# A change to a kernel

A Trainium2 kernel in raw Bass. Each change is traced through the code before it is run; then its result is given, and at the end why.

## The inputs

From the reference program:

~~~python
D_MODEL = 1024
BATCH = 1
SEQ = 512
DEPTH = 1
D_MIX = D_MODEL
CONV_CH = D_MIX // 2
CONV_WIDTH = 31
FOX_HEADS = 8
FOX_HEAD_DIM = 64
FOX_WIDTH = FOX_HEADS * FOX_HEAD_DIM
Q_BLOCK = 128
N_MEM = 256
MEM_HEADS = 4
MEM_HEAD_DIM = 128
MEM_INNER = MEM_HEADS * MEM_HEAD_DIM
D_FF = 4 * D_MODEL
EPS = 1e-6
NEG_INF = -1e30
IN_COLS = 2 * CONV_CH + 3 * FOX_WIDTH + FOX_HEADS
DEPTH_2 = 2
CHUNK = 64
N_EVEN = (DEPTH_2 + 1) // 2
N_ODD = DEPTH_2 // 2
RMS_EPS = 1e-6
DIFF_HEADS = 4
DIFF_HEAD_DIM = 64
DIFF_V_DIM = 2 * DIFF_HEAD_DIM
DIFF_WIDTH = DIFF_HEADS * DIFF_V_DIM
POOL_WINDOWS = (2, 4, 8, 16)
POOL_GROUPS = len(POOL_WINDOWS)
POOL_WIDTH = D_MODEL // 2
POOL_GROUP_DIM = POOL_WIDTH // POOL_GROUPS
AB_IN_WIDTH = 3 * DIFF_WIDTH + POOL_WIDTH
AB_OUT_IN = DIFF_WIDTH + POOL_WIDTH
GLA_HEADS = 4
GLA_KEY_DIM = D_MODEL // 2
GLA_VAL_DIM = D_MODEL
GLA_HK = GLA_KEY_DIM // GLA_HEADS
GLA_HV = GLA_VAL_DIM // GLA_HEADS
GLA_GATE_RANK = 16
GLA_GATE_TEMP = 16.0
def setup_inputs(seed=0):
    out = dict(first_inputs(seed))
    for name, value in second_inputs(seed + 1).items():
        if name != "x":
            out[name + "_2"] = value
    return out
def setup_inputs(seed=0):
    import zlib
    import numpy as np
    out = dict(_drawn_inputs(seed))
    spreads = {}
    factors = {'conv_ln_b': 3.274,
     'norm_mix_2': 3.688,
     'norm_ffn_2': 3.549,
     'norm_final_2': 2.826,
     'ab_lambda_2': 8.0,
     'ab_subln_2': 8.0,
     'gla_b_gk_2': 2.965,
     'gla_norm_2': 8.0}
    for name, (base, spread) in spreads.items():
        noise = np.random.default_rng([zlib.crc32(name.encode()), seed]).standard_normal(out[name].shape)
        drawn = base * np.exp(spread * noise) if base else spread * noise
        out[name] = jnp.asarray(drawn.astype(out[name].dtype))
    for name, factor in factors.items():
        out[name] = (out[name] * factor).astype(out[name].dtype)
    return out
~~~

## The kernel

This version passes the check below. Parts that the changes do not touch are left out, as marked.

~~~python
import itertools
from contextlib import ExitStack
import concourse.bass as bass
from concourse import mybir
P = 128
D = 1024
KT = D // P
S = 512
TT = S // P
NMEM = 256
EPS = 1e-6
F32 = mybir.dt.float32
# ... lines 13 to 15 left out
ALU = mybir.AluOpType
ACT = mybir.ActivationFunctionType
AX = mybir.AxisListType
VEC_LAYOUT = [("mix_pre", 8), ("mix_post", 8), ("mem_pre", 8), ("mem_post", 8), ("memkv", 8),
              ("mlp_pre", 8), ("mlp_post", 8), ("mix2_0", 8), ("mix2_1", 8), ("ffn2_0", 8),
              ("ffn2_1", 8), ("final", 8), ("conv_w", 4 * 31), ("conv_b", 4), ("ln_g", 4),
              ("ln_b", 4), ("b_forget", 1), ("subln", 1), ("pool_scale", 4), ("b_gk", 4),
              ("gla_norm", 8), ("lam", 4), ("eps", 1), ("fsum", 8)]
VEC = {}
_at = 0
for _n, _c in VEC_LAYOUT:
    VEC[_n] = _at
    _at += _c
NVEC = _at
CONV_W = 31
PAD = CONV_W - 1
UW = S + PAD
NQ = 73
FFN_CHUNKS = 4
HALVES = (slice(0, S // 2), slice(S // 2, S))
TAIL_BANKS = (4, 5, 6, 0)
TAIL_STAT = (7, 1)
def each(stages, kind, n):
    return [(f"{p}_{kind}", n) for p in stages]
POSTS = ["o1", "o2", "m3"]
MLPS = ["m3", "f0", "f1"]
ATTS = [("fox", 32), ("mem", 16), ("dif", 32)]
FOX_S, FOX_T, FOX_O = (4, 5, 2), 0, 1
FRONT_TAPS = 34
K_BANKS = (3, 4, 1, 2)
OUT_BANKS = (3, 6, 7, 4, 0, 1, 2, 5)
OUT_FILL = 15
DIF_T, DIF_O, DIF_F = 4, (5, 6), 7
U_BANKS = (7, 6, 7, 7)
U_READ = {2: 0, 3: 1, 5: 2, 8: 3}
U_DOUBLE = 3
CK_BANKS = (5, 0, 1, 2)
Z_BANKS = (3, 4, 6, 7)
E_BANKS = (5, 2)
COUT_BANKS = (6, 7, 0, 1, 2, 3, 4, 5)
VALUES_AHEAD = 2
LOG_TILES = (0, 1, 6, 7)
TAPS = 5
OPENING = 10
MK_READ = (2, 6)
MV_READ = (10, 14)
LN_SUM = (4, 6)
LN_STAT = (5, 7)
LN_XC = 6
LN_SQ = 6
LN_RSQRT = 7
LN_NORM = 8
LN_GATE = 8
SIDE_TAPS = 8
SIDE_RING = 6
SIDE_FIRST = 8
SIDE_SECOND = 6
SIDE_ADDS = {13: 2, 14: 2, 15: 2, 16: 1, 17: 2, 18: 2, 19: 1, 20: 2}
POOL_QUADS = 7
ACT_SCALED = 6
FAMILIES = {
    "ah": each(["m1", "mm", "m2", "m3", "b", "f0", "c", "f1"], "ah", 8),
    "xsq": [("m1_xsq", 8), ("mm_xsq", 3), ("ln_sq", 4), ("m2_xsq", 8), ("m3_xsq", 8), ("b_xsq", 8),
            ("sub_sq", 4), ("f0_xsq", 8), ("c_xsq", 8), ("f1_xsq", 8), ("fin_xsq", 8)],
# ... lines 80 to 86 stand in the diff
    "hlow": each(MLPS, "hlow", 32), "yread": each(MLPS, "yread", 32), "ys": each(MLPS, "ys", 8),
    "x": each(["o1", "o2", "m3", "o3", "f0", "o4", "f1"], "x", 8),
    "ysq": each(POSTS, "ysq", 8), "ysum": each(POSTS, "ysum", 7), "yg": each(POSTS, "yg", 8),
    "ystat": each(POSTS, "ystat", 1),
    "scores": [(f"{p}_scores", n) for p, n in ATTS], "max": [(f"{p}_max", n) for p, n in ATTS],
    "exp": [(f"{p}_exp", n) for p, n in ATTS],
    "probs": [("fox_probs", 2 * (16 - ACT_SCALED)), ("mem_probs", 16), ("dif_probs", 16)],
    "trans": [("fox_trans", 32), ("mem_trans", 16), ("dif_trans", 16)],
    "tcopy": [("fox_tcopy", 32), ("mem_tcopy", 16), ("dif_tcopy", 16)],
    "pv": [("fox_pv", 16), ("mem_pv", 16), ("dif_pv", 16)],
    "high": [("mem_high", 4), ("sub_high", 4), ("gla_high", 8)],
    "low": [("u_low", 4), ("mem_low", 4), ("sub_low", 4), ("gla_low", 8)],
    "read": [("m1_ga_read", 8), ("m1_q_read", 4), ("m1_k_read", 4), ("m1_mk_read", 2),
             ("m2_q_read", 4), ("b_bq_read", 4), ("b_bk_read", 4), ("c_cq_read", 4),
             ("c_ck_read", 4), ("c_cg_read", 8)],
    "quad": [("ga_quad", 3), ("v_quad", 3), ("mv_quad", 1), ("out_quad", 3), ("mq_quad", 3), ("m3_quad", 3),
             ("bq_quad", 3), ("bv_quad", 3), ("bu_quad", 3), ("bout_quad", 3), ("f0_quad", 3), ("cq_quad", 3), ("cv0_quad", 3),
             ("cv1_quad", 3), ("cout_quad", 3), ("f1_quad", 3)],
    "v_read": [("m1_v_read", 4), ("m1_mv_read", 2), ("b_v_read", 4), ("b_u_read", 4), ("c_v_read", 8)],
    "small": [("m1_f_done", 1), ("m1_f_sum", 1), ("mm_stat", 2), ("ln_stat", 2), ("mo_half", 4), ("lam_sum", 1),
              ("sub_stat", 4), ("c_gk_done", 1), ("c_z_done", 4)],
    "prep": [("m1_wf", 1), ("m1_f_z", 2), ("lam_prod", 1), ("pool_r", 4), ("c_wgk", 1),
             ("c_gk_read", 1)],
    "spabs": [("sg_spabs", 4), ("ff_spabs", 1), ("su_spabs", 4), ("cz_spabs", 4), ("cs_spabs", 8)],
    "spexp": [("sg_spexp", 4), ("ff_spexp", 1), ("su_spexp", 4), ("cz_spexp", 4), ("cs_spexp", 8)],
    "ln1": [("sg_ln1", 4), ("ff_ln1", 1), ("su_ln1", 4), ("cz_ln1", 4), ("cs_ln1", 8)],
    "elem": [("sg_arg", 4), ("ln_xc", 4), ("ln_norm", 4), ("dif_ocopy", 4),
             ("cz_log", 4), ("cs_arg", 8)],
    "gate": [("sg_done", 4), ("su_done", 4), ("cs_done", 8)],
}
for _kind in ("ln", "rb"):
    FAMILIES[_kind] = [("m1_" + _kind, 1), ("mm_" + _kind, 2)] + each(
        ["ln", "o1y", "m2", "o2y", "m3", "m3y", "b"], _kind, 1) + [("sub_" + _kind, 4)] + each(
        ["f0", "c"], _kind, 1) + [("gla_o" + _kind, 4)] + each(["f1", "fin"], _kind, 1)
SHARED = {}
for _kind, _signals in FAMILIES.items():
    _n = 0
    for _signal, _steps in _signals:
        SHARED[_signal] = (_kind, _n)
        _n += _steps
LEVELS = [64, 32, 16, 8, 4, 2, 1]
UP0 = [2, 3, 4, 5, 0, 1, 2, 3]
UPM = [0, 1, 2, 3, 4, 5, 0, 1]
POST_T = {"m2": 4, "m3": 4, "b": 6}
POST_SQ = {"m1": (6, 7), "m2": (5, 6), "m3": (5, 6), "b": (4, 5)}
UP1 = [6, 0, 1, 2, 3, 4, 5, 6]
def build(nc, xT, memT, wstream, vecs, w_f, w_gk, gk_up, pool_w, bands, ident_d, masks_bf, gla_masks, out):
    ctx = ExitStack()
    with ctx:
        def sb(name, shape, dt=F32):
            return ctx.enter_context(nc.sbuf_tensor(name, shape, dt))
        sems = {}
        def sem(name):
            name = SHARED[name][0] if name in SHARED else name
            if name not in sems:
                sems[name] = ctx.enter_context(nc.semaphore(name))
            return sems[name]
        def nth(name, n):
            return n + SHARED[name][1] if name in SHARED else n
        X = sb("X", [P, KT, S])
        AH = sb("AH", [P, KT, S], F32R)
        AL = sb("AL", [P, KT, S], F32R)
        HH = sb("HH", [P, KT, S], F32R)
        HL = sb("HL", [P, KT, S], F32R)
# ... lines 151 to 154 left out
        MIX = sb("MIX", [P, 20, S])
        TMP = sb("TMP", [P, 8, S])
        RB = sb("RB", [P, S])
        IDENT = sb("IDENT", [P, P])
        ONES = sb("ONES", [P, P])
# ... lines 160 to 171 left out
        B = [ctx.enter_context(nc.psum_tensor(f"bank{i}", [P, S], F32)) for i in range(8)]
# ... lines 173 to 215 left out
        def _(pool):
# ... lines 217 to 220 left out
            def side_adds():
                for n in range(2, 2 * SIDE_TAPS):
# ... lines 223 to 226 left out
                    nc.gpsimd.tensor_tensor(acc, acc, side_product(n), ALU.add).then_inc(sem("side_add"), 1)
# ... lines 228 to 272 left out
        SG = MIX[:, 12:16, :]
# ... lines 274 to 283 left out
        YTAIL = Yf[:, 0:2 * S].rearrange("p (t n) -> p t n", n=S)
# ... lines 285 to 302 left out
        def _(pe):
# ... lines 304 to 377 left out
            def stat(p, cols=False, bank=7):
                pe.wait_ge(sem(f"{p}_sum"), nth(f"{p}_sum", 7 if p in POST_SQ else 6))
                mm(B[bank][:], ONES[:], SUM, start=True, stop=True).then_inc(sem(f"{p}_stat"), 1)
                if cols:
                    for t in range(TT):
                        last = mm(B[6][:, t:t + 1], SUM[:, t * P:(t + 1) * P], ONES[:, 0:1],
                                  start=True, stop=True)
                    last.then_inc(sem(f"{p}_statc"), 1)
            def post_stat(p):
                pe.wait_ge(sem(f"{p}_ysum"), nth(f"{p}_ysum", 7))
                mm(B[7][:], ONES[:], SUM, start=True, stop=False)
                pe.wait_ge(sem(f"{p}_ysq"), nth(f"{p}_ysq", 8))
                mm(B[7][:], ONES[:], TMP[:, 5, :], start=False, stop=True).then_inc(sem(f"{p}_ystat"), 1)
# ... lines 391 to 427 left out
            for _ in range(OPENING):
                mm(B[3][:, 0:P], ONES[:], ONES[:], start=True, stop=True)
# ... lines 430 to 450 left out
            for j in range(4):
                if j < 2:
                    pe.wait_ge(sem("m1_q_read"), nth("m1_q_read", j + 1))
                else:
                    pe.wait_ge(sem("mm_sum"), nth("mm_sum", 5))
                unit(B[K_BANKS[j]][:], a_high, a_low, n=U0["k"] + j)
            pe.wait_ge(sem("m1_q_read"), nth("m1_q_read", 3))
            mm(B[5][:, 0:NMEM], ONES[:], TMP[:, 4, 0:NMEM], start=True, stop=True).then_inc(sem("mm_stat"), 1)
            for t in range(2):
                last = mm(B[5][:, NMEM + t:NMEM + t + 1], TMP[:, 4, t * P:(t + 1) * P], ONES[:, 0:1],
# ... lines 461 to 513 left out
                for k in range(4):
                    if k % 2 == 0:
                        pe.wait_ge(sem(f"raw_split{k // 2}"), nth(f"raw_split{k // 2}", n // 4 + 1))
                    pe.wait_ge(sem("u_low"), nth("u_low", k + 1))
                    for j in range(3):
                        wh = WH[:, k // 2, 4 * (k % 2) + j, :]
                        wl = WL[:, k // 2, 4 * (k % 2) + j, :]
                        mm(B[OUT_BANKS[j]][:], wh, AH[:, k, :], start=(k == 0), stop=False)
                        mm(B[OUT_BANKS[j]][:], wh, AL[:, k, :], start=False, stop=False)
                        mm(B[OUT_BANKS[j]][:], wl, AH[:, k, :], start=False, stop=False)
                    yield
            filler = mem_projections()
            out_filler = out_first()
            pe.wait_ge(sem("const_in"), nth("const_in", 16 * 3))
            pe.wait_ge(sem("m1_k_read"), nth("m1_k_read", 4))
            pe.wait_ge(sem("mm_ln"), nth("mm_ln", 2))
            pe.wait_ge(sem("cum_mid"), nth("cum_mid", 1))
            pe.wait_ge(sem("cum_low"), nth("cum_low", 1))
            fox = fox_steps()
            def fox_transposes(j, half):
                if j == 0 and half == 0:
                    pe.wait_ge(sem("m1_v_read"), nth("m1_v_read", 4))
                else:
                    pe.wait_ge(sem("fox_tcopy"), nth("fox_tcopy", 2 * j + half))
                if j < ACT_SCALED:
                    pe.wait_ge(sem("fox_scaled"), nth("fox_scaled", 2 * j + half + 1))
                else:
                    pe.wait_ge(sem("fox_probs"), nth("fox_probs", 2 * (j - ACT_SCALED) + half + 1))
                for kb in range(fox[j][2] // P):
                    last = nc.tensor.transpose(B[FOX_T][:, kb * P:(kb + 1) * P], FP[half][:, j % 3, kb * P:(kb + 1) * P], IDENT[:])
                last.then_inc(sem("fox_trans"), 1)
            for i in range(len(fox) + 3):
                if i < len(fox):
                    p, qt, kl = fox[i]
                    if i == 1:
                        pe.wait_ge(sem("m1_v_read"), nth("m1_v_read", 3))
                    if i:
                        pe.wait_ge(sem("fox_exp"), nth("fox_exp", 2 * i - 1))
                    banks = [B[FOX_S[(2 * i + half) % 3]] for half in range(2)]
                    for half in range(2):
                        r = slice(64 * half, 64 * half + 64)
                        mm(banks[half][:, 0:kl], Q[r, p, qt * P:(qt + 1) * P], K[r, p, 0:kl], start=True, stop=False)
                    for half in range(2):
                        mm(banks[half][:, 0:kl], BF[0:72, 3 + 2 * p + half, :], CUM3[:, 0:kl], start=False, stop=False)
                        mm(banks[half][:, kl - P:kl], BF[:, 0, :], BF[:, 1, :], start=False, stop=True).then_inc(sem("fox_scores"), 1)
                j = i - 2
                if 0 <= j < len(fox):
                    fox_transposes(j, 0)
                if i >= OUT_FILL:
                    next(out_filler, None)
                else:
                    next(filler, None)
                if 0 <= j < len(fox):
                    fox_transposes(j, 1)
                j = i - 3
                if 0 <= j < len(fox):
                    p, qt, kl = fox[j]
                    if j % 4 == 0 and p:
                        pe.wait_ge(sem("fox_low"), nth("fox_low", p))
                    pe.wait_ge(sem("fox_tcopy"), nth("fox_tcopy", 2 * j + 2))
                    for kb in range(kl // P):
                        for half in range(2):
                            h = 2 * p + half
                            last = mm(B[FOX_O][64 * half:64 * half + 64, qt * P:(qt + 1) * P], V[:, kb, h * 64:(h + 1) * 64],
# ... lines 578 to 587 stand in the diff
            def quad_then_units(name, count, h, l, ready, read, banks=(0, 1, 2, 3, 4, 5, 0, 1)):
                quad(U0[name], [B[b] for b in banks[0:4]], h, l, f"{name}_quad", ready)
                for j in range(4, count):
                    if banks[j] in banks[:j]:
                        pe.wait_ge(sem(read), nth(read, banks.index(banks[j]) + 1))
                    unit(B[banks[j]][:], h, l, n=U0[name] + j)
            for _ in out_filler:
                pass
            n = U0["out"]
            for k in range(KT):
                u, kk = k // 2, k % 2
                if kk == 0:
                    pe.wait_ge(sem(f"raw_split{u}"), nth(f"raw_split{u}", n // 4 + 1))
                if k >= 4:
                    pe.wait_ge(sem("fox_low"), nth("fox_low", k - 3))
                for j in ((3,) if k < 4 else (0, 1, 2, 3)):
                    o = B[OUT_BANKS[j]][:]
                    wh = WH[:, u, 4 * kk + j, :]
                    wl = WL[:, u, 4 * kk + j, :]
                    h, l = (AH[:, k, :], AL[:, k, :]) if k < 4 else (HH[:, k, :], HL[:, k, :])
                    mm(o, wh, h, start=(k == 0), stop=False)
                    mm(o, wh, l, start=False, stop=False)
                    last = mm(o, wl, h, start=False, stop=(k == KT - 1))
                    if k == KT - 1 and j < 3:
                        last.then_inc(sem("out_quad"), 1)
                if kk == 1:
                    last.then_inc(sem("unit_done"), 1)
            for j in range(4, 8):
                if OUT_BANKS[j] in OUT_BANKS[:j]:
                    pe.wait_ge(sem("o1_yg"), nth("o1_yg", OUT_BANKS.index(OUT_BANKS[j]) + 1))
                unit(B[OUT_BANKS[j]][:], lambda k: AH[:, k, :] if k < 4 else HH[:, k, :],
                     lambda k: AL[:, k, :] if k < 4 else HL[:, k, :], n=n + j)
            post_stat("o1")
            quad(U0["mq"], B[0:4], a_high, a_low, "mq_quad", tiles_ready("m2_al"), None, tiles_ready("m2_ah"), lambda: stat("m2"))
            def q_ready(i):
                if i < 3:
                    pe.wait_ge(sem("m2_q_read"), nth("m2_q_read", (1, 2, 4)[i]))
            attention("mem", lambda st, s, bank: mm(bank[:, 0:NMEM], Q[:, st[0], st[1] * P:(st[1] + 1) * P],
                                                    MK[:, st[0], :], start=True, stop=True),
                      lambda h, kb: MV[:, kb, h * P:(h + 1) * P],
                      lambda h, qt, bank: bank[:, qt * P:(qt + 1) * P], q_ready)
            for j in range(4):
                s = j
                pe.wait_ge(sem(f"raw_split{s}"), nth(f"raw_split{s}", U0["mo"] // 4 + 1))
                for half in range(2):
                    t = 2 * j + half
                    if t >= 4:
                        pe.wait_ge(sem("o2_yg"), nth("o2_yg", t - 3))
                    for k in range(4):
                        if t == 0:
                            pe.wait_ge(sem("mem_low"), nth("mem_low", k + 1))
                        kk = 4 * half + k
                        mm(B[t % 4][:], WH[:, s, kk, :], HH[:, k, :], start=(k == 0), stop=False)
                        mm(B[t % 4][:], WH[:, s, kk, :], HL[:, k, :], start=False, stop=False)
                        last = mm(B[t % 4][:], WL[:, s, kk, :], HH[:, k, :], start=False, stop=(k == 3))
                    last.then_inc(sem("mo_half" if half == 0 else "unit_done"), 1)
            post_stat("o2")
            def unit_half(bank, h, l, slot, c, done):
                for k in range(KT):
                    mm(bank[:, c], WH[:, slot, k, :], h(k)[:, c], start=(k == 0), stop=False)
                    mm(bank[:, c], WH[:, slot, k, :], l(k)[:, c], start=False, stop=False)
                    last = mm(bank[:, c], WL[:, slot, k, :], h(k)[:, c], start=False, stop=(k == KT - 1))
                last.then_inc(sem(done), 1)
            def fin_stat(half):
                pe.wait_ge(sem("tail_sum"), nth("tail_sum", half + 1))
                mm(B[TAIL_STAT[half]][:, HALVES[half]], ONES[:], SUM[:, HALVES[half]], start=True, stop=True).then_inc(sem("tail_stat"), 1)
            def mlp(p, name, before=None, up=UP0, xbanks=(0, 1, 2, 3, 4, 5), tail=False):
                def bank_read(j):
                    pe.wait_ge(sem(before), nth(before, xbanks.index(up[j]) + 1))
                def chunk(i, first, halved=False):
                    q0 = U0[name] // 4
                    if first:
                        quad(U0[name], [B[b] for b in up[0:4]], a_high, a_low, f"{p}_quad", tiles_ready(f"{p}_al"),
                             bank_read if before else None, tiles_ready(f"{p}_ah") if p == "m3" else None)
# ... lines 662 to 694 left out
            mlp("m3", "mlp", up=UPM)
            post_stat("m3")
# ... lines 697 to 710 left out
            mm(B[6][:, 0:2], ONES[0:64, :], ST[0:64, 8:10], start=True, stop=True).then_inc(sem("lam_sum"), 1)
# ... lines 712 to 752 left out
            def head_stat(h):
                pe.wait_ge(sem("sub_sq"), nth("sub_sq", h + 1))
                pe.wait_ge(sem("dif_ocopy"), nth("dif_ocopy", h + 1))
                mm(B[DIF_O[h % 2]][:], ONES[:], Y[:, 4, :], start=True, stop=True).then_inc(sem("sub_stat"), 1)
# ... lines 757 to 812 left out
            mlp("f0", "ffn0", "o3_x")
# ... lines 814 to 933 left out
            for h in range(4):
# ... lines 935 to 970 left out
                mm(B[5][:], ONES[:], GT[:, 2, :], start=True, stop=True).then_inc(sem("gla_ostat"), 1)
# ... lines 972 to 992 left out
            mlp("f1", "ffn1", "o4_x", UP1, COUT_BANKS, tail=True)
            fin_stat(1)
        @block.scalar
        def _(act):
# ... lines 997 to 1066 left out
            for t in range(KT):
# ... lines 1068 to 1075 left out
                if t >= 3:
                    act.wait_ge(sem("m1_sum"), nth("m1_sum", t - 2))
# ... lines 1078 to 1089 left out
            def gate_log(j):
                act.wait_ge(sem("m1_ga_read"), nth("m1_ga_read", j + 1 if j < 2 else j + 3))
                softplus_of_minus_abs(TMP[:, 4 + j % 2, :], SG[:, j, :], "sg", j)
            def gate_exp(j):
                act.wait_ge(sem("sg_arg"), nth("sg_arg", j + 1))
                nc.scalar.activation(SG[:, j, :], SG[:, j, :], ACT.Exp).then_inc(sem("sg_done"), 1)
# ... lines 1096 to 1124 left out
            def side_taps(first, last):
                for n in range(first, last):
# ... lines 1127 to 1131 left out
                    nc.scalar.activation(side_product(n), U[:, c, j:j + S], ACT.Copy,
                                         scale=vec("conv_w", c * CONV_W + j)).then_inc(sem("side_tap"), 1)
            act.wait_ge(sem("mm_sum"), nth("mm_sum", 5))
# ... lines 1135 to 1150 left out
            def conv_tail(i):
                if i == LN_SQ:
                    for c in range(4):
                        act.wait_ge(sem("ln_xc"), nth("ln_xc", c + 1))
                        nc.scalar.activation(Y[:, c, :], SG[:, c, :], ACT.Square).then_inc(sem("ln_sq"), 1)
                if i == LN_RSQRT:
                    rsqrt(B[7][:], B[7][:], 4 * P, "ln", ("ln_stat", 2))
# ... lines 1158 to 1166 left out
                if 0 <= c < 4:
                    act.wait_ge(sem("ln_aff"), nth("ln_aff", c + 1))
                    softplus_of_minus_abs(Y[:, c, :], SG[:, c, :], "su", c)
# ... lines 1170 to 1224 left out
            normed_post("m2", "mem_pre", x_tiles("o1_x"))
            rsqrt(RB[:], B[7][:], D, "m2", ("m2_stat", 1))
# ... lines 1227 to 1230 left out
            normed_post("m3", "mlp_pre", x_tiles("o2_x"))
# ... lines 1232 to 1258 left out
            mlp("m3", "mlp", "mlp_post", UPM)
# ... lines 1260 to 1290 left out
            def head_high(h):
                act.wait_ge(sem("sub_o"), nth("sub_o", h + 1))
                nc.scalar.activation(HH[:, 4 + h, :], SG[:, h, :], ACT.Copy).then_inc(sem("sub_high"), 1)
# ... lines 1294 to 1320 left out
            normed("f0", "ffn2_0", x_tiles("o3_x"))
            mlp("f0", "ffn0")
# ... lines 1323 to 1407 left out
            normed("f1", "ffn2_1", x_tiles("o4_x"))
            mlp("f1", "ffn1", banks=UP1)
# ... lines 1410 to 1429 left out
        def _(dve):
            v = nc.vector
            count = {}
            def done(ins, name):
                count[name] = count.get(name, 0) + 1
                return count[name]
            def own(ins, name):
                dve.wait_ge(sem(name), nth(name, done(ins, name)))
# ... lines 1438 to 1441 left out
            def square_sum(p, t):
                if t == 3:
                    dve.wait_ge(sem(f"{p}_xsq"), nth(f"{p}_xsq", 4))
                    own(v.tensor_tensor(Y[:, 0:2, :], Y[:, 0:2, :], Y[:, 2:4, :], ALU.add).then_inc(sem(f"{p}_sum"), 1), f"{p}_sum")
                    done(v.tensor_tensor(SUM, Y[:, 0, :], Y[:, 1, :], ALU.add).then_inc(sem(f"{p}_sum"), 1), f"{p}_sum")
                elif t > 3:
                    dve.wait_ge(sem(f"{p}_xsq"), nth(f"{p}_xsq", t + 1))
                    dve.wait_ge(sem(f"{p}_sum"), nth(f"{p}_sum", t - 2))
                    own(v.tensor_tensor(SUM, SUM, Y[:, t, :], ALU.add).then_inc(sem(f"{p}_sum"), 1), f"{p}_sum")
            def read_rows(first, j, bank, name, dst, scale=1.0, rb=RB[:], in_quad=None):
# ... lines 1452 to 1455 left out
                if scale == 1.0:
                    ins = v.tensor_tensor(dst, bank, rb, ALU.mult)
                else:
                    ins = v.scalar_tensor_tensor(out=dst, in0=bank, scalar=scale, in1=rb, op0=ALU.mult, op1=ALU.mult)
# ... lines 1460 to 1471 left out
            def probabilities(p, i):
# ... lines 1473 to 1477 left out
                own(v.reciprocal(SUMI[:, n % 8:n % 8 + subs], SUMI[:, n % 8:n % 8 + subs]).then_inc(sem("dve_step"), 1), "dve_step")
# ... lines 1479 to 1481 left out
                else:
                    p1 = TMP[:, (i % 3) * subs + 1, 0:kl]
                    own(v.tensor_scalar(p1, p1, SUMI[:, n % 8 + 1:n % 8 + 2], ST[:, 12:13], ALU.mult, ALU.mult).then_inc(sem(f"{p}_recip"), 1), f"{p}_recip")
                    done(v.scalar_tensor_tensor(out=p0, in0=p0, scalar=SUMI[:, n % 8:n % 8 + 1], in1=p1,
                                                op0=ALU.mult, op1=ALU.subtract).then_inc(sem(f"{p}_probs"), 1), f"{p}_probs")
            def attention(p, each=None):
                a = ATT[p]
                for i in range(len(a["steps"]) + 1):
# ... lines 1490 to 1493 left out
                    if each:
                        each(i)
# ... lines 1496 to 1501 left out
            done(v.memset(ONES[:], 1.0).then_inc(sem("ones"), 1), "ones")
            done(v.memset(GT[:, 1, :], 0.0).then_inc(sem("gk_clear"), 1), "gk_clear")
            own(v.memset(WF[:], 0.0).then_inc(sem("dve_step"), 1), "dve_step")
            dve.wait_ge(sem("vec_in"), nth("vec_in", 16))
            def first_square(t):
                dve.wait_ge(sem("m1_xsq"), nth("m1_xsq", t + 1))
                own(v.tensor_tensor(SUM, SUM, B[POST_SQ["m1"][t % 2]][:], ALU.add).then_inc(sem("m1_sum"), 1), "m1_sum")
# ... lines 1509 to 1515 left out
            own(v.tensor_tensor(WF[:, :, 0:8], TMP[:, 7, 0:64].rearrange("p (k n) -> p k n", n=8),
                                vec("mix_pre", 0, KT).unsqueeze(2).to_broadcast([P, KT, 8]), ALU.mult).then_inc(sem("m1_wf"), 1), "m1_wf")
            done(v.memset(U[:, :, 0:PAD], 0.0).then_inc(sem("dve_step"), 1), "dve_step")
            dve.wait_ge(sem("m1_rb"), nth("m1_rb", 1))
            def conv_taps():
                for c in range(0, 4, 2):
                    own_taps = list(range(CONV_W)) if c == 0 else [0] + list(range(1 + SIDE_TAPS, CONV_W - 1)) + ["side", CONV_W - 1]
                    for j in own_taps:
                        for cc in (c, c + 1):
                            acc = B[6 + cc % 2][:]
                            if count.get("conv", 0) >= 2:
                                dve.wait_ge(sem("conv"), nth("conv", count["conv"] - 1))
                            if j == "side":
                                dve.wait_ge(sem("side_add"), nth("side_add", 2 * SIDE_TAPS - 2))
                                done(v.tensor_tensor(acc, side_sum(cc % 2), acc, ALU.add).then_inc(sem("conv"), 1), "conv")
                                yield
                                continue
                            w = vec("conv_w", cc * CONV_W + j)
                            if j == 0:
                                ins = v.tensor_scalar(acc, U[:, cc, 0:S], w, vec("conv_b", cc), ALU.mult, ALU.add)
                            else:
                                ins = v.scalar_tensor_tensor(out=SG[:, cc, :] if j == CONV_W - 1 else acc, in0=U[:, cc, j:j + S],
                                                             scalar=w, in1=acc, op0=ALU.mult, op1=ALU.add)
                            done(ins.then_inc(sem("conv"), 1), "conv")
                            yield
            taps = conv_taps()
            def conv(n):
# ... lines 1543 to 1546 left out
            def gate_arg(j):
                dve.wait_ge(sem("sg_ln1"), nth("sg_ln1", j + 1))
                done(sigmoid_arg(SG[:, j, :], SG[:, j, :], TMP[:, 4 + j % 2, :]).then_inc(sem("sg_arg"), 1), "sg_arg")
            def value_scaled(j):
# ... lines 1551 to 1556 left out
                own(v.tensor_tensor(o, o, RB[:], ALU.mult).then_inc(sem("dve_step"), 1), "dve_step")
            def gated(j):
                p = (2, 3, 6, 7)[j]
                dve.wait_ge(sem("sg_done"), nth("sg_done", j + 1))
                done(v.tensor_tensor(U[:, j, PAD:UW], B[p if p < 4 else p - 6][:], SG[:, j, :], ALU.mult).then_inc(sem("m1_ga_read"), 1), "m1_ga_read")
            read_ga(0, SG[:, 0, :])
            read_ga(1, SG[:, 1, :])
            value_scaled(0)
            value_scaled(1)
            gate_arg(0)
            gate_arg(1)
            gated(0)
            gated(1)
            dve.wait_ge(sem("m1_ga_read"), nth("m1_ga_read", 4))
            dve.wait_ge(sem("m1_rc"), nth("m1_rc", 1))
            conv(2)
            read_ga(4, SG[:, 2, :])
            conv(4)
            gate_arg(2)
            read_ga(5, SG[:, 3, :])
            conv(4)
            gate_arg(3)
            for j in (2, 3):
                value_scaled(j)
                conv(4)
                gated(j)
                if j == 2:
                    dve.wait_ge(sem("m1_f_done"), nth("m1_f_done", 1))
                    own(v.tensor_tensor(TMP[:, 7, :], B[2][:], RB[:], ALU.mult).then_inc(sem("m1_f_z"), 1), "m1_f_z")
            dve.wait_ge(sem("m1_ga_read"), nth("m1_ga_read", 8))
            conv(4)
            done(v.memset(CUM3[:], 0.0).then_inc(sem("dve_step"), 1), "dve_step")
            for t in range(KT):
                dve.wait_ge(sem("mm_ah"), nth("mm_ah", t + 1))
                dve.wait_ge(sem("mm_copy"), nth("mm_copy", 2 * (t // 2) + 2))
                done(v.tensor_tensor(ML[:, t, :], mem_bank(t), f32(MH[:, t, :]), ALU.subtract).then_inc(sem("mm_al"), 1), "mm_al")
                if t in (3, 5):
                    conv(2)
            def mem_sum():
                dve.wait_ge(sem("mm_xsq"), nth("mm_xsq", 2))
                own(v.tensor_tensor(B[1][:], TMP[:, 0, :], B[1][:], ALU.add).then_inc(sem("mm_sum"), 1), "mm_sum")
                dve.wait_ge(sem("mm_xsq"), nth("mm_xsq", 3))
                own(v.tensor_tensor(TMP[:, 1, :], TMP[:, 1, :], B[2][:], ALU.add).then_inc(sem("mm_sum"), 1), "mm_sum")
                own(v.tensor_tensor(TMP[:, 0, 0:NMEM], TMP[:, 1, NMEM:S], B[1][:, NMEM:S], ALU.add).then_inc(sem("mm_sum"), 1), "mm_sum")
                own(v.tensor_tensor(B[1][:, 0:NMEM], TMP[:, 1, 0:NMEM], B[1][:, 0:NMEM], ALU.add).then_inc(sem("mm_sum"), 1), "mm_sum")
                done(v.tensor_tensor(TMP[:, 4, 0:NMEM], TMP[:, 0, 0:NMEM], B[1][:, 0:NMEM], ALU.add).then_inc(sem("mm_sum"), 1), "mm_sum")
            for j in range(4):
                read_rows(U0["q"], j, B[(3 + j) % 6][:], "m1_q_read", Q[:, j, :], scale=64 ** -0.5)
                if j == 0:
                    dve.wait_ge(sem("m1_f_sum"), nth("m1_f_sum", 1))
                    own(v.tensor_scalar(TMP[0:8, 7, :], B[0][0:8, :], vec("b_forget", parts=8), None, ALU.add).then_inc(sem("m1_f_z"), 1), "m1_f_z")
                    mem_sum()
                if j == 1:
                    dve.wait_ge(sem("ff_ln1"), nth("ff_ln1", 1))
                    own(sigmoid_arg(TMP[0:8, 7, :], TMP[0:8, 7, :], TMP[0:8, 6, :]).then_inc(sem("dve_step"), 1), "dve_step")
                    own(v.tensor_tensor_scan(out=CUM, data0=ONES[0:8, 0:1].to_broadcast([8, S]), data1=TMP[0:8, 7, :],
                                             initial=0.0, op0=ALU.mult, op1=ALU.subtract).then_inc(sem("cum"), 1), "cum")
                if j == 2:
                    dve.wait_ge(sem("cum_high"), nth("cum_high", 1))
                    done(v.tensor_tensor(TMP[0:8, 7, :], CUM, CUM3[0:8, :], ALU.subtract).then_inc(sem("cum_rest"), 1), "cum_rest")
                if j == 3:
                    dve.wait_ge(sem("cum_mid0"), nth("cum_mid0", 1))
                    done(v.tensor_tensor(CUM3[64:72, :], TMP[0:8, 7, :], CMID[:], ALU.subtract).then_inc(sem("cum_low"), 1), "cum_low")
                conv(6 if j < 3 else 2)
            for j in range(4):
                read_rows(U0["k"], j, B[K_BANKS[j]][:], "m1_k_read", K[:, j, :])
                conv(1 if j < 2 else 5 if j == 2 else 0)
            conv(FRONT_TAPS)
            def read_mk(j):
                dve.wait_ge(sem("mm_rb"), nth("mm_rb", 1))
                dve.wait_ge(sem("side_add"), nth("side_add", 2 * SIDE_TAPS - 2))
                dve.wait_ge(sem("unit_done"), nth("unit_done", U0["mk"] + 2 * j + 2))
# ... lines 1629 to 1639 stand in the diff
                    done(v.tensor_tensor(TMP[:, 3, :], Y[:, 0, :], Y[:, 1, :], ALU.add).then_inc(sem("ln_sum"), 1), "ln_sum")
            def conv_norm(i):
                c = 2 * (i - LN_NORM)
                if 0 <= c < 4:
                    dve.wait_ge(sem("ln_rb"), nth("ln_rb", 1))
                    for cc in (c, c + 1):
                        done(v.tensor_tensor(SG[:, cc, :], SG[:, cc, :], B[7][:], ALU.mult).then_inc(sem("ln_norm"), 1), "ln_norm")
                    for cc in (c, c + 1):
                        dve.wait_ge(sem("ln_norm"), nth("ln_norm", cc + 1))
                        done(v.tensor_scalar(SG[:, cc, :], SG[:, cc, :], vec("ln_g", cc), vec("ln_b", cc),
                                             ALU.mult, ALU.add).then_inc(sem("ln_aff"), 1), "ln_aff")
            def conv_gate(i):
                c = i - LN_GATE - 1
                if 0 <= c < 4:
                    dve.wait_ge(sem("su_ln1"), nth("su_ln1", c + 1))
                    done(sigmoid_arg(Y[:, c, :], SG[:, c, :], Y[:, c, :]).then_inc(sem("su_arg"), 1), "su_arg")
                c = i - LN_GATE - 3
                if 0 <= c < 4:
                    dve.wait_ge(sem("su_done"), nth("su_done", c + 1))
                    u = B[6 + c % 2][:]
                    own(v.tensor_tensor(u, SG[:, c, :], u, ALU.mult).then_inc(sem("u_done"), 1), "u_done")
                    own(v.tensor_scalar(AH[:, c, :], u, 1.0, 1.0, ALU.mult, ALU.mult).then_inc(sem("u_high"), 1), "u_high")
                    done(v.tensor_tensor(AL[:, c, :], u, f32(AH[:, c, :]), ALU.subtract).then_inc(sem("u_low"), 1), "u_low")
            def fox_split(m):
                dve.wait_ge(sem("fox_high"), nth("fox_high", m + 1))
                done(v.tensor_tensor(HL[:, 4 + m, :], B[FOX_O][:], f32(HH[:, 4 + m, :]),
                                     ALU.subtract).then_inc(sem("fox_low"), 1), "fox_low")
            fox = fox_steps()
            for i in range(len(fox) + 4):
                if i < len(fox):
                    for half in range(2):
                        n = 2 * i + half
                        dve.wait_ge(sem("fox_scores"), nth("fox_scores", n + 1))
                        if n >= 8:
                            dve.wait_ge(sem("fox_exp"), nth("fox_exp", n - 7))
                        done(v.tensor_reduce(MAXI[:, n % 8:n % 8 + 1], B[FOX_S[n % 3]][:, 0:fox[i][2]],
                                             AX.X, ALU.max, negate=True).then_inc(sem("fox_max"), 1), "fox_max")
                if i >= 7 and i % 4 == 3:
                    fox_split((i - 7) // 4)
                if i == LN_XC:
                    dve.wait_ge(sem("ln_stat"), nth("ln_stat", 1))
                    for c in range(4):
                        done(v.scalar_tensor_tensor(out=SG[:, c, :], in0=B[7][:], scalar=-1.0 / (4 * P), in1=SG[:, c, :],
                                                    op0=ALU.mult, op1=ALU.add).then_inc(sem("ln_xc"), 1), "ln_xc")
                conv(TAPS - 3)
                if i in MK_READ:
                    read_mk(MK_READ.index(i))
                if i < ACT_SCALED:
                    n = 2 * i % 8
                    dve.wait_ge(sem("fox_exp"), nth("fox_exp", 2 * i + 2))
                    done(v.reciprocal(SUMI[:, n:n + 2], SUMI[:, n:n + 2]).then_inc(sem("fox_recip"), 1), "fox_recip")
                conv(3)
                if ACT_SCALED < i <= len(fox):
                    j = i - 1
                    n = 2 * j % 8
                    dve.wait_ge(sem("fox_exp"), nth("fox_exp", 2 * j + 2))
                    own(v.reciprocal(SUMI[:, n:n + 2], SUMI[:, n:n + 2]).then_inc(sem("dve_step"), 1), "dve_step")
                    for half in range(2):
                        p0 = FP[half][:, j % 3, 0:fox[j][2]]
                        done(v.tensor_scalar(p0, p0, SUMI[:, n + half:n + half + 1], None, ALU.mult).then_inc(sem("fox_probs"), 1), "fox_probs")
                conv_norm(i)
                conv_gate(i)
                conv_tail(i)
# ... lines 1703 to 1709 left out
            def y_sum(p):
                for t in range(KT - 1):
                    dve.wait_ge(sem(f"{p}_ysq"), nth(f"{p}_ysq", t + 1))
                    if t == 0:
                        own(v.tensor_copy(SUM, TMP[:, 4, :]).then_inc(sem(f"{p}_ysum"), 1), f"{p}_ysum")
                    else:
                        own(v.tensor_tensor(SUM, SUM, TMP[:, 4 + t % 2, :], ALU.add).then_inc(sem(f"{p}_ysum"), 1), f"{p}_ysum")
            def x_update(p, q, gain):
                o = B[POST_T[q]][:]
                def scaled(t):
                    return done(v.tensor_tensor(o, Y[:, t, :], B[7][:], ALU.mult).then_inc(sem("dve_step"), 1), "dve_step")
                def add_square(t):
                    dve.wait_ge(sem(f"{q}_xsq"), nth(f"{q}_xsq", t + 1))
                    own(v.tensor_tensor(SUM, SUM, B[POST_SQ[q][t % 2]][:], ALU.add).then_inc(sem(f"{q}_sum"), 1), f"{q}_sum")
                dve.wait_ge(sem(f"{p}y_rb"), nth(f"{p}y_rb", 1))
                n = scaled(0)
                for t in range(KT):
                    dve.wait_ge(sem("dve_step"), nth("dve_step", n))
                    done(v.tensor_tensor(X[:, t, :], X[:, t, :], o, ALU.add).then_inc(sem(f"{p}_x"), 1), f"{p}_x")
# ... lines 1729 to 1736 left out
            x_update("o1", "m2", "mem_pre")
# ... lines 1738 to 1744 left out
            x_update("o2", "m3", "mlp_pre")
            def tail_x(p, n):
# ... lines 1747 to 1752 left out
                own(v.tensor_tensor(o, Y[:, t, c], o, ALU.add).then_inc(sem("tail_step"), 1), "tail_step")
                own(v.tensor_tensor(o, o, RB[:, c], ALU.mult).then_inc(sem("tail_step"), 1), "tail_step")
                done(v.tensor_tensor(X[:, t, c], X[:, t, c], o, ALU.add).then_inc(sem("tail_x"), 1), "tail_x")
            def tail_sum(half):
                c = HALVES[half]
                dve.wait_ge(sem("tail_sq"), nth("tail_sq", 2 * half + 1))
                own(v.tensor_tensor(SUM[:, c], SUM[:, c], Y[:, KT - 2, c], ALU.add).then_inc(sem("tail_step"), 1), "tail_step")
                dve.wait_ge(sem("tail_sq"), nth("tail_sq", 2 * half + 2))
                done(v.tensor_tensor(SUM[:, c], SUM[:, c], Y[:, KT - 1, c], ALU.add).then_inc(sem("tail_sum"), 1), "tail_sum")
# ... lines 1762 to 1767 left out
            def mlp(p, name, q=None, gain=None, post=False, tail=False):
                own(v.memset(Y[:], 0.0).then_inc(sem("dve_step"), 1), "dve_step")
# ... lines 1770 to 1778 left out
                def down(i):
                    for j in range(KT):
                        dve.wait_ge(sem("unit_done"), nth("unit_done", U0[name] + 16 * i + 8 + j + 1))
                        v.tensor_tensor(Y[:, j, :], Y[:, j, :], B[4 + j % 2][:],
                                        ALU.add).then_inc(sem(f"{p}_yread"), 1)
# ... lines 1784 to 1790 left out
                for j in range(KT - 2 if tail else KT):
# ... lines 1792 to 1794 left out
                    if post and j == KT - 1:
                        o = B[4 + j % 2][:]
                        v.tensor_tensor(o, Y[:, j, :], o, ALU.add).then_inc(sem(f"{p}_yread"), 1)
# ... lines 1798 to 1800 left out
                    v.tensor_tensor(Y[:, j, :], Y[:, j, :], B[4 + j % 2][:], ALU.add).then_inc(sem(f"{p}_yread"), 1)
# ... lines 1802 to 1806 left out
                    else:
                        dve.wait_ge(sem(f"{p}_ys"), nth(f"{p}_ys", n))
                        done(v.tensor_tensor(X[:, j, :], X[:, j, :], Y[:, j, :], ALU.add).then_inc(sem(f"{p}_x"), 1), f"{p}_x")
# ... lines 1810 to 1828 left out
            def add_square(p, t):
                dve.wait_ge(sem(f"{p}_ysq"), nth(f"{p}_ysq", t + 1))
                if t == 0:
                    own(v.tensor_copy(SUM, TMP[:, 4, :]).then_inc(sem(f"{p}_ysum"), 1), f"{p}_ysum")
                else:
                    own(v.tensor_tensor(SUM, SUM, TMP[:, 4 + t % 2, :], ALU.add).then_inc(sem(f"{p}_ysum"), 1), f"{p}_ysum")
            mlp("m3", "mlp", post=True)
            dve.wait_ge(sem("m3_yg"), nth("m3_yg", KT))
            x_update("m3", "b", "mix2_0")
# ... lines 1838 to 1843 left out
            done(v.tensor_scalar(ST[:, 13:14], vec("subln"), 0.8, None, ALU.mult).then_inc(sem("dve_step"), 1), "dve_step")
            dve.wait_ge(sem("lam_exp"), nth("lam_exp", 1))
            own(v.tensor_tensor(ST[:, 12:13], ST[:, 10:11], ST[:, 11:12], ALU.subtract).then_inc(sem("dve_step"), 1), "dve_step")
            own(v.tensor_scalar(ST[:, 12:13], ST[:, 12:13], 0.2, None, ALU.add).then_inc(sem("dve_step"), 1), "dve_step")
# ... lines 1848 to 1855 left out
            def head_copy(h):
                dve.wait_ge(sem("sub_sq"), nth("sub_sq", h + 1))
                done(v.tensor_copy(SG[:, h, :], B[DIF_O[h % 2]][:]).then_inc(sem("dif_ocopy"), 1), "dif_ocopy")
            def head_norm(h):
                dve.wait_ge(sem("dif_ocopy"), nth("dif_ocopy", h + 1))
                dve.wait_ge(sem("sub_rb"), nth("sub_rb", h + 1))
                done(v.scalar_tensor_tensor(out=SG[:, h, :], in0=SG[:, h, :], scalar=ST[:, 13:14], in1=B[DIF_O[h % 2]][:],
                                            op0=ALU.mult, op1=ALU.mult).then_inc(sem("sub_o"), 1), "sub_o")
            def head_split(h):
                dve.wait_ge(sem("sub_high"), nth("sub_high", h + 1))
                done(v.tensor_tensor(HL[:, 4 + h, :], SG[:, h, :], f32(HH[:, 4 + h, :]), ALU.subtract).then_inc(sem("sub_low"), 1), "sub_low")
# ... lines 1867 to 1881 left out
            def x_add(p, name, q, gain, banks=(0, 1, 2, 3, 4, 5, 0, 1)):
                for t in range(KT):
# ... lines 1884 to 1887 left out
                    done(v.tensor_tensor(X[:, t, :], X[:, t, :], B[banks[t]][:], ALU.add).then_inc(sem(f"{p}_x"), 1), f"{p}_x")
# ... lines 1889 to 1894 left out
            own(v.memset(WGK, 0.0).then_inc(sem("dve_step"), 1), "dve_step")
            done(v.tensor_tensor(WGK[:, :, 0:16], GT[:, 0, 0:128].rearrange("p (k n) -> p k n", n=16),
                                 vec("mix2_1", 0, KT).unsqueeze(2).to_broadcast([P, KT, 16]), ALU.mult).then_inc(sem("c_wgk"), 1), "c_wgk")
            x_add("o3", "bout", "f0", "ffn2_0")
            mlp("f0", "ffn0", "c", "mix2_1")
# ... lines 1900 to 1902 left out
            own(v.memset(TMP[:, 5, :], 1.0).then_inc(sem("dve_step"), 1), "dve_step")
            own(v.memset(TMP[:, 5, 0:S:P], 0.0).then_inc(sem("dve_step"), 1), "dve_step")
# ... lines 1905 to 1907 left out
            def logit(h):
                dve.wait_ge(sem("c_z_done"), nth("c_z_done", h + 1))
                done(v.tensor_scalar(BC[:, h, :], B[Z_BANKS[h]][:], vec("b_gk", h), None, ALU.add).then_inc(sem("c_z_read"), 1), "c_z_read")
            def cumulate(h):
                dve.wait_ge(sem("cz_ln1"), nth("cz_ln1", h + 1))
                own(sigmoid_arg(BC[:, h, :], BC[:, h, :], TMP[:, LOG_TILES[h], :]).then_inc(sem("cz_log"), 1), "cz_log")
                done(v.tensor_tensor_scan(out=BC[:, h, :], data0=TMP[:, 5, :], data1=BC[:, h, :], initial=0.0,
                                          op0=ALU.mult, op1=ALU.add).then_inc(sem("gla_b"), 1), "gla_b")
# ... lines 1916 to 1985 left out
            def silu_gate(j):
                dve.wait_ge(sem("cs_ln1"), nth("cs_ln1", j + 1))
                own(sigmoid_arg(GT[:, j % 2, :], Y[:, j, :], GT[:, j % 2, :]).then_inc(sem("cs_arg"), 1), "cs_arg")
# ... lines 1989 to 1994 left out
            for h in range(4):
# ... lines 1996 to 2000 left out
                own(v.tensor_copy(states[0], upd[0]).then_inc(sem("gla_st"), 1), "gla_st")
                for c in (1, 2):
                    own(v.scalar_tensor_tensor(out=states[c], in0=states[c - 1], scalar=EL[:, h, c:c + 1],
                                               in1=upd[c], op0=ALU.mult, op1=ALU.add).then_inc(sem("gla_st"), 1), "gla_st")
# ... lines 2005 to 2009 left out
                done(v.tensor_tensor(GT[:, 2, :], GT[:, 2, :], GT[:, 3, :], ALU.add).then_inc(sem("gla_ss"), 1), "gla_ss")
# ... lines 2011 to 2028 left out
            x_add("o4", "cout", "f1", "ffn2_1", COUT_BANKS)
            mlp("f1", "ffn1", "fin", tail=True)
    return nc
def kernel(**inputs):
# ... lines 2033 to 2078 left out
    put("conv_w", g["conv_w"][0].reshape(CONV_W, 4, P).transpose(2, 1, 0).reshape(P, 4 * CONV_W))
# ... lines 2080 to 2131 left out
~~~

## The check

Each version is built for the chip and then run in the instruction-level simulator with its race detector on. The run must end, and the outputs must be finite and agree with the reference within bounds. A version can fail by a data race, a semaphore race, a deadlock, NaN or inf, wrong values, a read of memory that it has not written, or a refusal by the build. The simulator fills memory that was never written with NaN and refuses most reads of bytes that still belong to an earlier tile. The race detector takes semaphore waits and drains, with what follows from them, as order. Queue order serves between TensorE's matmuls and transposes, except in the row-tile case below; on another engine it does not order a compute instruction's write after an earlier compute instruction's read, whatever the distance. It also counts as data races, when nothing orders them, two engines on one PSUM bank and 32-partition quadrant, reads included; two matmuls from different row tiles of one tiling mode into one bank and quadrant; and two Pool instructions in which different Q7 cores both read or both write the same 16 partitions, the cores being counted from each operand's start partition. A wait on an engine's compute instruction covers its earlier compute instructions. Most reads of SBUF or PSUM bytes last written under another tensor's name are refused, padding included.

## Change 1, to the kernel above

~~~diff
--- before.py
+++ after.py
@@ -80,7 +80,7 @@
     "rc": [("m1_rc", 1), ("b_rc", 1), ("lam_exp", 1), ("c_rc", 1)],
     "lnc": each(["m1", "b", "c"], "lnc", 1),
     "al": each(["m1", "mm", "m2", "m3", "b", "f0", "c", "f1"], "al", 8),
-    "sum": [("m1_sum", 7), ("mm_sum", 5), ("ln_sum", 2)] + each(["m2", "m3", "b"], "sum", 7) + each(["f0", "c", "f1", "fin"], "sum", 6),
+    "sum": [("m1_sum", 7), ("mm_sum", 5), ("ln_sum", 3)] + each(["m2", "m3", "b"], "sum", 7) + each(["f0", "c", "f1", "fin"], "sum", 6),
     "stat": each(["m1", "m2", "m3", "b", "f0", "c", "f1", "fin"], "stat", 1),
     "statc": each(["m1", "b", "c"], "statc", 1),
     "relu": each(MLPS, "relu", 32), "hsq": each(MLPS, "hsq", 32), "hhigh": each(MLPS, "hhigh", 32),
@@ -578,10 +578,11 @@
                                       FT[half][:, j % 2, kb * P:(kb + 1) * P], start=(kb == 0), stop=(kb == kl // P - 1))
                     last.then_inc(sem("fox_pv"), 1)
                 if i == LN_STAT[0]:
-                    pe.wait_ge(sem("ln_sum"), nth("ln_sum", 1))
-                    mm(B[7][:], ONES[:], TMP[:, 3, :], start=True, stop=True).then_inc(sem("ln_stat"), 1)
+                    pe.wait_ge(sem("ln_sum"), nth("ln_sum", 2))
+                    mm(B[7][:], ONES[:], TMP[:, 3, :], start=True, stop=False)
+                    mm(B[7][:], ONES[:], YTAIL[:, 0, :], start=False, stop=True).then_inc(sem("ln_stat"), 1)
                 if i == LN_STAT[1]:
-                    pe.wait_ge(sem("ln_sum"), nth("ln_sum", 2))
+                    pe.wait_ge(sem("ln_sum"), nth("ln_sum", 3))
                     mm(B[7][:], ONES[:], TMP[:, 3, :], start=True, stop=True).then_inc(sem("ln_stat"), 1)
                 if i < 5:
                     next(filler, None)
@@ -1629,11 +1630,13 @@
                 done(v.tensor_tensor(MK[:, 2 * j:2 * j + 2, :], B[3][:].rearrange("p (h n) -> p h n", n=NMEM),
                                      TMP[:, 4, NMEM:S].unsqueeze(1).to_broadcast([P, 2, NMEM]), ALU.mult).then_inc(sem("m1_mk_read"), 1), "m1_mk_read")
             def conv_tail(i):
+                if i == LN_SUM[0] - 1:
+                    dve.wait_ge(sem("conv"), nth("conv", 2 * CONV_W))
+                    done(v.tensor_tensor(TMP[:, 3, :], SG[:, 0, :], SG[:, 1, :], ALU.add).then_inc(sem("ln_sum"), 1), "ln_sum")
                 if i == LN_SUM[0]:
                     conv(4 * CONV_W)
                     dve.wait_ge(sem("conv"), nth("conv", 4 * CONV_W - 2 * SIDE_TAPS + 2))
-                    own(v.tensor_tensor(YTAIL, SG[:, 0:2, :], SG[:, 2:4, :], ALU.add).then_inc(sem("dve_step"), 1), "dve_step")
-                    done(v.tensor_tensor(TMP[:, 3, :], YTAIL[:, 0, :], YTAIL[:, 1, :], ALU.add).then_inc(sem("ln_sum"), 1), "ln_sum")
+                    done(v.tensor_tensor(YTAIL[:, 0, :], SG[:, 2, :], SG[:, 3, :], ALU.add).then_inc(sem("ln_sum"), 1), "ln_sum")
                 if i == LN_SUM[1]:
                     dve.wait_ge(sem("ln_sq"), nth("ln_sq", 4))
                     own(v.tensor_tensor(Y[:, 0:2, :], Y[:, 0:2, :], Y[:, 2:4, :], ALU.add).then_inc(sem("dve_step"), 1), "dve_step")
~~~

### Trace

1. Hunks in order.
 - `FAMILIES["sum"]`: `ln_sum` takes 3 steps instead of 2, so later signals on the shared `sum` semaphore move up by one.
 - PE at `LN_STAT[0]` (i=5): waits for `ln_sum` 2, then runs two matmuls into `B[7]`, over `TMP[:, 3, :]` and `YTAIL[:, 0, :]`. At `LN_STAT[1]` (i=7) the wait becomes 3.
 - DVE `conv_tail`: a new branch at i=3 waits for `conv` 62 and writes `TMP[:, 3, :]` from SG 0 and 1. The i=4 branch writes only `YTAIL[:, 0, :]` from SG 2 and 3. One `own(... "dve_step")` goes.

2. Semaphore numbering. Before `ln_sum` stand `m1_sum` (7) and `mm_sum` (5), so `ln_sum` has offset 12. Its three increments are 13, 14 and 15, and `m2_sum` now starts at 15 instead of 14. Increments are made at i=3, i=4 and i=6, one each, all by DVE. PE waits for 14 and then 15. The printed users of later sums go through `nth` or `own`, which add `SHARED[name][1]`. For `m2` the first value is 16, one above the last of `ln`. The count agrees with the enlarged table.

3. Is `conv` 62 issued by i=3? In the generator the c=0 pair yields 31 taps times 2 = 62. The c=2 pair has 1 + 21 + 1 + 1 = 24 entries, times 2 = 48, so the total is 110, which equals `4 * CONV_W - 2 * SIDE_TAPS + 2`. Taking `conv(n)` as n yields (its body is left out), the front loops issue 2+4+4, then 4+4, then 4, then 2+2, then 6+6+6+2, then 1+1+5: 53. `conv(FRONT_TAPS)` brings 87. Each fox step adds 2+3, so after i=0..3 the count is 107. The 62 needed is well below 87, so the wait cannot starve. Values 61 and 62 are the j=30 taps writing `SG[:, 0, :]` and `SG[:, 1, :]`. The new add therefore reads finished data.

4. Does the moved write of `TMP[:, 3, :]` hit a live tenant? Formerly it followed all 110 conv steps; now it comes after 107 are issued, with 108 (`side_sum(1)`) and 109, 110 still to come. The question is whether `side_sum` lies in `TMP[:, 3, :]`. The definitions of `side_product`, `side_sum` and `FP` are left out, so this is not decided on the printed lines. Printed users of TMP near here are tiles 0, 1, 4 in `mem_sum`, 4 and 5 in the gates, 6 and 7 in the forget path, and `TMP[:, 4, NMEM:S]` in `read_mk`. None names tile 3. By i=3 DVE has also passed the `side_add` 14 wait in `read_mk(0)` at i=2, so every Pool add is finished by then, and with it the ACT products that the adds read. Only a DVE read of a sum tile could still be pending. No printed line shows a conflict.

5. Is SG 0 or 1 changed between i=3 and the statistic? The next printed writer is `ln_xc` at i=6, which waits for `ln_stat` 1. That comes after PE's wait for `ln_sum` 2, which covers both DVE adds. So the write in place comes after the reads.

6. The i=4 branch. `conv(4 * CONV_W)` exhausts the generator and the wait for 110 covers SG 2 and 3. The new operand order is two SBUF tiles of `[P, S]` to one SBUF tile, all on 128 partitions: legal for VectorE. The removed `own` also waited for the YTAIL pair before the second add; that second add no longer exists, so nothing reads YTAIL on DVE. The `dve_step` count is kept by `count`, which falls with the instruction, so later printed own-waits stay matched. Any other-engine wait on `dve_step` by literal number is not printed.

7. The lost fence. The old `own` held DVE until its earlier work was done. The wait for `conv` 110 remains and is placed after everything issued before it in that call. Only the new YTAIL add follows it, and its consumer waits through `ln_sum`. At i=5 the reduce writes `MAXI[:, 2:3]` under its own `fox_exp` 3 wait. No missing edge appears.

8. PE reading `YTAIL[:, 0, :]`. It is `Yf[:, 0:S]`; the definition of `Yf` is left out, the slice being taken as the start of Y. The bytes are written at i=4 and read after `ln_sum` 2. The life of this tile now extends to PE's read. The next printed writer is ACT at `LN_SQ` (6): `Y[:, c, :]` Square, after `ln_xc` c+1. `ln_xc` is issued after DVE's wait for `ln_stat` 1, whose increment sits on the second matmul. The chain PE, DVE, ACT orders the overwrite. The matmul form matches `head_stat`, which multiplies `ONES[:]` with `Y[:, 4, :]`, so the shape `[128, 512]` is legal and fits one bank.

9. Accumulation in `B[7]`. The first matmul has `start=True`, the second `start=False, stop=True`, with no PE instruction between. The Trainium skill's PSUM page says the first matmul clears the written-bits of its bank and quadrants, sets those of its output, and a later one without the flag adds where they are set. Both outputs cover all 512 columns, so the sum is SG0+SG1+SG2+SG3 over partitions, the same total as before up to fp32 rounding.

10. Is `B[7]` free at i=5? It holds the conv accumulators for cc = 1 and 3. The final tap with `in1=acc` from it is within `conv` 110, and DVE's second `ln_sum` increment follows that wait. PE's wait for 2 instead of 1 is therefore essential, and it is there. With a wait for 1 the bank would still be in use; the printed line says 2.

11. The second statistic. At i=6 DVE runs `ln_xc` (after `ln_stat` 1) before `conv_tail(6)`, which writes `TMP[:, 3, :]` again. The first matmul's read of tile 3 is covered by that same wait. PE at i=7 waits for 3, the increment at i=6. The old `LN_STAT` pairing holds, and DVE's waits on PE at i=6 need only PE's i=5, so no cycle forms.

12. Weighing. The semaphore values, the bank handover and the overwrite of YTAIL all close. The riskiest new access is the earlier write of `TMP[:, 3, :]` at i=3, whose former tenants lie partly in unprinted lines; after it comes PE's read of `YTAIL[:, 0, :]`, closed by `dve.wait_ge(sem("ln_stat"), nth("ln_stat", 1))` ahead of `ln_xc`. If the first risk were real it would show as a race or wrong values, but no printed line supports that. The version is expected to pass.

Verdict before the run: it passes the check (chance of passing: 76 in 100).

### Result

The version passed the check. It also gave the right result on a Trainium2 chip.

## Why change 1 passed

A near version failed with a data race:

~~~text
PsumBankConflict: PSUM bank conflict (core 0): PE WRITE(bank7) and the earlier DVE READ(bank7) both use PSUM bank 7, partitions 0-31, and nothing orders them: the earlier instruction is DVE instruction #191 and engine PE is only synchronized with DVE instructions through #187.
[cut]
~~~

From that version to this one:

~~~diff
--- before.py
+++ after.py
@@ -579,7 +579,6 @@
                     last.then_inc(sem("fox_pv"), 1)
                 if i == LN_STAT[0]:
-                    pe.wait_ge(sem("ln_sum"), nth("ln_sum", 1))
+                    pe.wait_ge(sem("ln_sum"), nth("ln_sum", 2))
                     mm(B[7][:], ONES[:], TMP[:, 3, :], start=True, stop=False)
-                    pe.wait_ge(sem("ln_sum"), nth("ln_sum", 2))
                     mm(B[7][:], ONES[:], YTAIL[:, 0, :], start=False, stop=True).then_inc(sem("ln_stat"), 1)
                 if i == LN_STAT[1]:
~~~

The easiest break was `B[7]`. It still holds the conv accumulator for cc = 3 (`acc = B[6 + cc % 2][:]`) when the new i = 3 add posts the first `ln_sum`. By the printed step counts, 107 of the 110 conv steps are issued by then. Of the remaining three, 108 (`side`, cc = 3) and 110 (last tap, cc = 3) read `B[7]`.

`pe.wait_ge(sem("ln_sum"), nth("ln_sum", 2))` now stands before the first matmul. The second increment follows DVE's wait for conv 110, so it covers every accumulator read.

The near version waited for 1 before its first matmul and for 2 only before the second. Its message fits: PE is synchronized through DVE #187, and the conflicting read is #191. The message names neither instruction. In the printed order conv step 110 stands four DVE instructions after the second `tensor_reduce` of i = 4, so #187 is likely that reduce, which comes after the i = 3 add, and #191 likely step 110. The differing hunk only moves the wait for 2 ahead of the first matmul, in place of the wait for 1.

The deciding rule, two engines on one bank and quadrant without order, is in the message; the Trainium skill's PSUM page states the same hazard as real on trn2. The passing version also ran right on a chip. The near version on a chip: not run.

The trace in hindsight. Step 10 decided it: it names the cc = 1 and 3 accumulators in `B[7]` and says that a wait for 1 would leave the bank in use, which is the near version's fault. Recounted: 53 + 34 + 20 = 107 conv steps, 62 + 48 = 110, `ln_sum` offset 7 + 5 = 12, `MAXI` slot 10 % 8 = 2 with `fox_exp` 3. One clause is false: step 11 says that DVE's waits on PE at i = 6 need only PE's i = 5, but its `fox_scores` waits for 13 and 14 need the scores of PE's i = 6. No cycle forms all the same, since PE issues those scores before its i = 7 wait for `ln_sum` 3. Steps 3 and 4 rested on left-out lines, the body of `conv` and the definition of `side_sum`, and step 8 on that of `Yf`. The pass settles the doubt over the early write of `TMP[:, 3, :]` in step 4 and the place of `YTAIL` in step 8.

To carry over. When a sum is split so that its first part is ready earlier, check that the matmul using it still waits until other engines have finished with its PSUM bank, since the old single wait may have guarded the bank as well as the operand.
